# A change to a kernel

A Trainium2 kernel in raw Bass. Each change is traced through the code before it is run; then its result is given, and at the end why.

## The inputs

From the reference program:

~~~python
D_MODEL = 1024
BATCH = 1
SEQ = 512
DEPTH = 2
GRID_W = 64
CTX_LEN = 256
NORM_EPS = 1e-6
HEAD_DIM = D_MODEL // 16
GLA_HEADS = 4
GLA_DV = HEAD_DIM
GLA_DK = HEAD_DIM // 2
GLA_GATE_RANK = 16
GLA_TAU = 16.0
GLA_CHUNK = 64
NAT_HEADS = 4
NAT_DH = HEAD_DIM
NAT_WIN_R = 8
NAT_WIN_C = 16
DIFF_HEADS = 4
DIFF_DH = HEAD_DIM
Q_BLOCK = 128
ROPE_BASE = 10000.0
PEER_HEADS = 8
PEER_NKEYS = 128
PEER_EXPERTS = PEER_NKEYS * PEER_NKEYS
PEER_QDIM = 128
PEER_HALF = PEER_QDIM // 2
PEER_TOPK = 16
PEER_TOKEN_BLOCK = 128
GLA_WIDTH = GLA_HEADS * GLA_DV
NAT_WIDTH = NAT_HEADS * NAT_DH
DIFF_WIDTH = DIFF_HEADS * 2 * DIFF_DH
MIX_WIDTH = GLA_WIDTH + NAT_WIDTH + DIFF_WIDTH
PROJ_SIZES = (GLA_HEADS * GLA_DK, GLA_HEADS * GLA_DK, GLA_WIDTH, GLA_WIDTH, GLA_GATE_RANK, GLA_GATE_RANK,
              NAT_WIDTH, NAT_WIDTH, NAT_WIDTH, DIFF_WIDTH, DIFF_WIDTH, DIFF_WIDTH)
PROJ_WIDTH = sum(PROJ_SIZES)
kernel_name = "hybrid_gla_natten_diffattn_peer_dit"
def setup_inputs(seed: int = 0) -> dict:
    key = jax.random.key(seed)
    ks = jax.random.split(key, 21)
    D = D_MODEL
    def nrm(k, shape, s):
        return jax.random.normal(k, shape, jnp.float32) * s
    return {
        "x": nrm(ks[0], (BATCH, SEQ, D), 1.0),
        "c": nrm(ks[1], (BATCH, D), 1.0),
        "ctx": nrm(ks[2], (BATCH, CTX_LEN, D), 1.0),
        "c_ctx": nrm(ks[3], (D,), 1.0),
        "ada_w": nrm(ks[4], (DEPTH, D, 6 * D), 0.5 * D ** -0.5),
        "ada_b": nrm(ks[5], (DEPTH, 6 * D), 0.01),
        "norm1_g": 1.0 + nrm(ks[6], (DEPTH, D), 0.02),
        "norm2_g": 1.0 + nrm(ks[7], (DEPTH, D), 0.02),
        "w_in": nrm(ks[8], (DEPTH, D, PROJ_WIDTH), D ** -0.5),
        "gla_gate_up": nrm(ks[9], (DEPTH, 2, GLA_GATE_RANK, GLA_HEADS * GLA_DK), GLA_GATE_RANK ** -0.5),
        "gla_gate_b": 1.0 + nrm(ks[10], (DEPTH, 2, GLA_HEADS * GLA_DK), 0.1),
        "gla_norm_g": 1.0 + nrm(ks[11], (DEPTH, GLA_WIDTH), 0.02),
        "nat_rpb": nrm(ks[12], (DEPTH, NAT_HEADS, 2 * NAT_WIN_R - 1, 2 * NAT_WIN_C - 1), 0.1),
        "diff_lambda": nrm(ks[13], (DEPTH, 4, DIFF_DH), 0.1),
        "diff_norm_g": 1.0 + nrm(ks[14], (DEPTH, DIFF_WIDTH), 0.02),
        "w_out": nrm(ks[15], (DEPTH, MIX_WIDTH, D), MIX_WIDTH ** -0.5),
        "peer_wq": nrm(ks[16], (DEPTH, D, PEER_HEADS * PEER_QDIM), D ** -0.5),
        "peer_subkeys": nrm(ks[17], (DEPTH, 2, PEER_NKEYS, PEER_HALF), PEER_HALF ** -0.5),
        "peer_u": nrm(ks[18], (DEPTH, PEER_EXPERTS, D), D ** -0.5),
        "peer_v": nrm(ks[19], (DEPTH, PEER_EXPERTS, D), PEER_HEADS ** -0.5),
        "final_g": 1.0 + nrm(ks[20], (D,), 0.02),
    }
def setup_inputs(seed=0):
    import zlib
    import numpy as np
    out = dict(_drawn_inputs(seed))
    spreads = {}
    factors = {'ada_b': 3.184,
     'norm1_g': 5.821,
     'norm2_g': 15.387,
     'gla_gate_b': 5.074,
     'gla_norm_g': 8.0,
     'nat_rpb': 8.0,
     'diff_lambda': 5.866,
     'diff_norm_g': 37.867,
     'final_g': 8.747}
    for name, (base, spread) in spreads.items():
        noise = np.random.default_rng([zlib.crc32(name.encode()), seed]).standard_normal(out[name].shape)
        drawn = base * np.exp(spread * noise) if base else spread * noise
        out[name] = jnp.asarray(drawn.astype(out[name].dtype))
    for name, factor in factors.items():
        out[name] = (out[name] * factor).astype(out[name].dtype)
    return out
~~~

## The kernel

This version passes the check below. Parts that the changes do not touch are left out, as marked.

~~~python
from contextlib import ExitStack
from math import exp as _exp
import numpy as np
import concourse.bass as bass
from concourse import mybir
ALU = mybir.AluOpType
ACT = mybir.ActivationFunctionType
F32 = mybir.dt.float32
U8 = mybir.dt.uint8
U32 = mybir.dt.uint32
AX_X = mybir.AxisListType.X
P = 128
# ... lines 13 to 31 left out
LEVEL_GROUPS = [LEVELS[0:4], LEVELS[4:7]]
# ... lines 33 to 46 left out
def shape_constants():
# ... lines 48 to 64 left out
    return {
        "rope": rope.reshape(SEQ, 128), "levels": levels.reshape(P, len(LEVELS) * P),
        "small": np.concatenate([np.eye(P, dtype=np.float32), block, window, iota], axis=1),
# ... lines 68 to 107 left out
class Chain:
    def __init__(self, eng, sem):
        self.eng, self.sem, self.count = eng, sem, 0
    def mark(self, ins):
        self.count += 1
        ins.then_inc(self.sem, 1)
        return self.count
# ... lines 115 to 137 left out
def setup(nc, m, PR, HT, first_w, scratch):
    with Stage(nc, "setup") as st:
# ... lines 140 to 148 left out
        tr = st.ps("tr", [P, 512])
# ... lines 150 to 156 left out
        with nc.Block() as block:
            @block.sync
            def _(sp):
# ... lines 160 to 162 left out
                sp.dma_start(m.small[:, :], m.c_small).then_inc(consts, 16)
# ... lines 164 to 197 left out
            def _(pe):
                pe.wait_ge(silu_ready, 1)
                pe.wait_ge(consts, 16)
                nc.tensor.transpose(tr[:, 0:2 * KD], silu_rows[:], m.small[0:2 * KD, 0:2 * KD]).then_inc(silu_tr, 1)
# ... lines 202 to 217 left out
            def _(dve):
# ... lines 219 to 222 left out
                nc.vector.tensor_copy(m.silu[:].rearrange("p s k -> p (s k)"), tr[:, 0:2 * KD]).then_inc(silu_col, 1)
                dve.wait_ge(consts, 16)
                for strip in range(4):
                    for stream in range(2):
                        one = m.small[32 * strip:32 * strip + 2, 32 * strip + 1 - stream:32 * strip + 2 - stream]
# ... lines 228 to 243 left out
def norm_modulate(nc, m, l, gain, which, t0, t1, HT, st, block, ht, rows_of, H=None, after=None, ready=False):
# ... lines 245 to 248 left out
    tr = st.ps("htr", [P, 2, 2, 512])
# ... lines 250 to 265 left out
    def _(act):
# ... lines 267 to 273 left out
        for i, t in enumerate(tiles):
            act.wait_ge(trs, i + 1)
            nc.scalar.activation(HT[:, 0:4, t * P:(t + 1) * P], tr[:, i % 2, 0].rearrange("p (k n) -> p k n", n=P),
                                 ACT.Copy).then_inc(ev0, 1)
    @block.vector
    def _(dve):
# ... lines 280 to 293 left out
        def evacuate(i):
            t = tiles[i]
            dve.wait_ge(trs, i + 1)
            nc.vector.tensor_copy(HT[:, 4:8, t * P:(t + 1) * P],
                                  tr[:, i % 2, 1].rearrange("p (k n) -> p k n", n=P)).then_inc(ev1, 1)
# ... lines 299 to 323 left out
    def _(pe):
        for i, t in enumerate(tiles):
# ... lines 326 to 329 left out
            for k in range(KD):
                mm = nc.tensor.transpose(tr[:, i % 2, k // 4, (k % 4) * P:(k % 4 + 1) * P],
                                         h[:, i % 2 if own else t, k * P:(k + 1) * P], m.ident)
# ... lines 333 to 518 left out
def build(nc, a, out, stop=None, keep=None):
# ... lines 520 to 523 left out
    m.c_small, m.c_rope, m.c_levels = a["small"], a["rope"], a["levels"]
# ... lines 525 to 527 left out
    with ExitStack() as ctx:
# ... lines 529 to 532 left out
        m.X = sb("X", [P, NT, D])
        m.silu = sb("silu", [P, 2, KD])
        m.ssq = sb("ssq", [P, NT])
        m.first_stat = sb("firststat", [P, 3, NT])
        m.rstat = sb("rstat", [P, 4, NT * HEADS])
        m.small = sb("small", [P, SMALL])
        m.pad = sb("rpbpad", [DEPTH * HEADS * 15, P])
        m.rpb_in = ctx.enter_context(nc.semaphore("rpb_in"))
        m.ident = m.small[:, 0:P]
        m.block = m.small[:, P:P + 256]
        m.window = m.small[:, P + 256:P + 256 + GRID_W]
        m.iota = m.small[:, P + 256 + GRID_W:SMALL]
        m.ug = [ctx.enter_context(nc.semaphore(f"u_rows{i}")) for i in range(RING)]
        m.hg = [ctx.enter_context(nc.semaphore(f"head_rows{i}")) for i in range(HEAD_RING - RING)]
        m.vg = [ctx.enter_context(nc.semaphore(f"v_rows{i}")) for i in range(RING)]
        m.first_w = [ctx.enter_context(nc.semaphore(f"first_w{i}")) for i in range(PROJ_RING[0])]
        m.kept_in = [ctx.enter_context(nc.semaphore(f"kept{i}")) for i in range(len(KEPT_COLUMNS))]
        for l in range(DEPTH):
            layer(nc, m, l, stop, out)
            if stop is not None:
                return
def layer(nc, m, l, stop, out):
    t0 = CT if l == DEPTH - 1 else 0
    with nc.sbuf_tensor(f"Y{l}", [P, NT, D], F32) as Y:
        with nc.sbuf_tensor(f"PR{l}", [P, NT, PROJ], F32) as PR:
            with nc.sbuf_tensor(f"HT{l}", [P, KD, TOK], F32) as HT, nc.sbuf_tensor(f"W{l}", [P, PROJ_RING[l], KD, 512], F32) as w:
                if l == 0:
                    setup(nc, m, PR, HT, w, Y)
                project(nc, m, l, HT, PR, w, Y)
                if stop == "proj":
                    return
            gla(nc, m, l, PR, Y)
            if stop == "gla":
                return
            neighbourhood(nc, m, l, PR, Y)
            if stop == "nat":
                return
            differential(nc, m, l, PR, Y)
            if stop == "diff":
                return
        experts(nc, m, l, t0, Y, out)
def bcast(ap, at, n):
    dims = [list(x) for x in ap.ap]
    return bass.AP(ap.tensor, ap.offset, dims[:at] + [[0, n]] + dims[at:])
def stretch(ap, n):
    dims = [list(x) for x in ap.ap]
    assert dims[-1][1] == 1
    return bass.AP(ap.tensor, ap.offset, dims[:-1] + [[0, n]])
# ... lines 581 to 586 stand in the diff
    tiles = list(range(t0, NT))
    T = len(tiles)
    items = [(n, g) for n in range(T) for g in range(2)]
    BUFS = 3
    copies_by = [sum(len(LEVEL_GROUPS[g]) for _, g in items[:i]) for i in range(len(items) + 1)]
    head_rows = [slice(32 * h, 32 * h + 32) for h in range(HEADS)]
    steps = [(d, n) for n in range(NT - 1) for d in range(2)]
    turns = [[(0, n) for n in range(4)], [(1, n) for n in range(4)], [(0, 4), (1, 4)]]
    with Stage(nc, f"gla{l}") as st:
        KQ = st.sb("KQ", [P, 2, TOK])
        B = st.sb("B", [P, 2, NT, P + 1])
        QW = st.sb("QW", [P, 2, TOK])
        S = st.sb("S", [P, 2, NT, 256])
        up, brow, bcol = st.sb("up", [32, 2, P]), st.sb("brow", [2, P]), st.sb("bcol", [P, 2])
        GT = st.sb("GT", [32, TOK])
        a, e, g = st.sb("a", [P, 2, TOK]), st.sb("e", [P, 2, TOK]), st.sb("g", [P, 2, TOK])
        run_on, tot = st.sb("runon", [P, NT, P + 1]), st.sb("tot", [P, 2, NT])
        KN = st.sb("KN", [P, 2, NT - 1, P])
        warm = st.sb("warm", [P, 1])
        masks = st.sb("masks", [P, len(LEVELS), P], U8)
        F = st.sb("F", [P, BUFS, 2, 4, P])
        logs = F[:, 1:3].rearrange("p b x n i -> p (b x n i)")[:, 0:2 * NT * (P + 1)].rearrange("p (d t s) -> p d t s", d=2, t=NT)
        Q = st.sb("Q", [P, 2, HEADS, P])
        A = st.sb("A", [P, 2, HEADS, P])
        banks = st.ps("banks", [P, 8, 512])
        Z = banks[:, 0:4].rearrange("p (d b) n -> p d (b n)", d=2)
        sc, own, O = banks[:, 0:4], banks[:, 4:6], banks[:, 6:8]
        small, blank, cleared, zeroed, loaded, reset = (st.sem(x) for x in (
            "small", "blank", "cleared", "zeroed", "loaded", "reset"))
        btr, bready, gtrs, gts, ktrs, qtrs, evk, evq = (st.sem(x) for x in (
            "btr", "bready", "gtrs", "gts", "ktrs", "qtrs", "evk", "evq"))
        zs, absz, lows, expz, lns, chain, scans, args = (st.sem(x) for x in (
            "zs", "absz", "lows", "expz", "lns", "chain", "scans", "args"))
        exits, tots, entries, kw, qw, kwtr, kn, upd, us = (st.sem(x) for x in (
            "exits", "tots", "entries", "kw", "qw", "kwtr", "kn", "upd", "us"))
        subs, absd, decays, tables, scs, cps, own_q, owns, own_copied, outs, ev = (st.sem(x) for x in (
            "subs", "absd", "decays", "tables", "scores", "copies", "ownq", "owns", "owncopied", "outs", "ev"))
        first_subs, turned_nat, nat_ev = st.sem("firstsubs"), st.sem("turnednat"), st.sem("natev")
        def nat_bank(c):
            return banks[:, 2 * c:2 * c + 2].rearrange("p b n -> p (b n)")
        def differences(eng, i, last):
            n, grp = items[i]
            t = tiles[n]
            for lv, s in enumerate(LEVEL_GROUPS[grp]):
                for d in range(2):
                    b = B[:, d, t, 1 - d:P + 1 - d].rearrange("p (n a s) -> p n a s", a=2, s=s)
                    border = b[:, :, 0:1, s - 1:s] if d == 0 else b[:, :, 1:2, 0:1]
                    ins = eng.tensor_tensor(halves(F[:, i % BUFS, d, lv], s, 4 * P * (1 - 2 * d)), b,
                                            stretch(bcast(border[:, :, 0], 2, 2), s), ALU.subtract)
            ins.then_inc(last, 1)
        with nc.Block() as block:
            @block.sync
            def _(sp):
                sp.dma_start(brow[:], m.a["gla_gate_b"][l]).then_inc(small, 16)
                sp.wait_ge(blank, 1)
                for d in range(2):
                    sp.dma_start(up[16 * d:16 * d + 16, d], m.a["gla_gate_up"][l, d]).then_inc(small, 16)
# ... lines 644 to 659 left out
            def _(pe):
                def keys_and_queries(first, last):
                    for x, (c0, sem, done) in enumerate(((GK, ktrs, evk), (GQ, qtrs, evq))):
                        if first:
                            pe.wait_ge(done, 1)
                        for t in range(first, last):
                            mm = nc.tensor.transpose(banks[:, 6 + x, (t - first) * P:(t - first + 1) * P], PR[:, t, c0:c0 + P], m.ident)
                        mm.then_inc(sem, 1)
                for half in range(2):
                    for t in range(4 * half, min(4 * half + 4, NT)):
                        mm = nc.tensor.transpose(banks[0:32, 4 + half, (t % 4) * P:(t % 4 + 1) * P], PR[:, t, GG:GG + 32], m.ident)
                    mm.then_inc(gtrs, 1)
                keys_and_queries(0, 4)
                pe.wait_ge(small, 48)
                nc.tensor.transpose(banks[:, 2, 0:2], brow[:], m.small[0:2, 0:2]).then_inc(btr, 1)
                pe.wait_ge(gts, 2)
                for d in range(2):
                    if d:
                        pe.wait_ge(bready, 1)
                    nc.tensor.matmul(Z[:, d, 0:512], up[:, d], GT[:, 0:512], start=True, stop=True)
                    nc.tensor.matmul(Z[:, d, 512:TOK], up[:, d], GT[:, 512:TOK], start=True, stop=True).then_inc(zs, 1)
                keys_and_queries(4, NT)
                if l:
                    pe.wait_ge(m.kept_in[1], 16 * AHEAD)
                for x, c0 in enumerate((NK, NQ)):
                    for c in range(2):
                        if x == 0:
                            pe.wait_ge(lows, c + 1)
                        else:
                            pe.wait_ge(nat_ev, c + 1)
                        for t in range(t0 if x else 0, NT):
                            mm = nc.tensor.transpose(nat_bank(c)[:, t * P:(t + 1) * P], PR[:, t, c0 + c * P:c0 + (c + 1) * P], m.ident)
                        mm.then_inc(turned_nat, 1)
                def own_scores(n):
                    t = tiles[n]
                    pe.wait_ge(own_q, n + 1)
                    if n >= 2:
                        pe.wait_ge(own_copied, n - 1)
                    nc.tensor.matmul(own[:, n % 2], KQ[:, 0, t * P:(t + 1) * P], Q[:, n % 2].rearrange("p h i -> p (h i)"),
                                     start=True, stop=True).then_inc(owns, 1)
                def scores(i):
                    pe.wait_ge(tables, i + 1)
                    if i:
                        pe.wait_ge(cps, copies_by[i])
                    else:
                        pe.wait_ge(nat_ev, 4)
                    for lv in range(len(LEVEL_GROUPS[items[i][1]])):
                        for h, rows in enumerate(head_rows):
                            mm = nc.tensor.matmul(sc[:, h, lv * P:(lv + 1) * P], F[rows, i % BUFS, 0, lv], F[rows, i % BUFS, 1, lv],
                                                  start=True, stop=True)
# ... lines 710 to 718 stand in the diff
                    for h in range(HEADS):
                        mm = nc.tensor.matmul(O[:, n % 2, 64 * h:64 * h + 64], A[:, n % 2, h], PR[:, t, GV + 64 * h:GV + 64 * h + 64],
                                              start=False, stop=h == HEADS - 1, skip_group_check=True)
                    mm.then_inc(outs, 1)
                own_scores(0)
                scores(0)
                for b, turn in enumerate(turns):
                    if b == 0:
                        pe.wait_ge(evk, 2)
                        pe.wait_ge(evq, 2)
                    if b == 2:
                        pe.wait_ge(kn, 1)
                    for i, (d, n) in enumerate(turn):
                        t = orders[d][n]
                        pe.wait_ge(kw, d + 1)
                        src = (g if d == 0 else e)[:, d, t * P:(t + 1) * P]
                        mm = nc.tensor.transpose(banks[:, 6 + b % 2, i * P:(i + 1) * P], src, m.ident)
                    mm.then_inc(kwtr, 1)
                own_scores(1)
                scores(1)
                scores(2)
                own_scores(2)
                pe.wait_ge(cleared, 2)
                for i, (d, n) in enumerate(steps):
                    t = orders[d][n]
                    if i >= 2:
                        pe.wait_ge(us, i - 1)
                    for h, rows in enumerate(head_rows):
                        mm = nc.tensor.matmul(banks[rows, 6 + i % 2, 64 * h:64 * h + 64], KN[:, d, n, rows],
                                              PR[:, t, GV + 64 * h:GV + 64 * h + 64], start=True, stop=True)
                    mm.then_inc(upd, 1)
                scores(3)
                pe.wait_ge(us, len(steps))
                pe.wait_ge(qw, 2)
                for i, (n, grp) in enumerate(items):
                    if i >= 3 and i + 1 < len(items):
                        scores(i + 1)
                    if n >= 2 and grp == 0 and n + 1 < T:
                        own_scores(n + 1)
                    if grp == 1:
                        output(n)
            @block.scalar
            def _(act):
                def keys(first, last):
                    act.wait_ge(ktrs, 1 + (first > 0))
                    nc.scalar.activation(KQ[:, 0, first * P:last * P], banks[:, 6, 0:(last - first) * P], ACT.Copy).then_inc(evk, 1)
                def turned(b):
                    act.wait_ge(kwtr, b + 1)
                    src = banks[:, 6 + b % 2, 0:len(turns[b]) * P].rearrange("p (n i) -> p n i", i=P)
                    into = KN[:, b, 0:4] if b < 2 else KN[:, :, 4]
                    nc.scalar.activation(into, src, ACT.Copy).then_inc(kn, 1)
                nc.scalar.activation(warm[:], m.ident[:, 0:1], ACT.Exp)
                keys(0, 4)
                act.wait_ge(bready, 1)
                for d in range(2):
                    act.wait_ge(zs, d + 1)
                    nc.scalar.activation(a[:, d], Z[:, d, 0:TOK], ACT.Abs, bias=bcol[:, d:d + 1]).then_inc(absz, 1)
                keys(4, NT)
                for d in range(2):
                    act.wait_ge(absz, d + 1)
                    nc.scalar.activation(e[:, d], a[:, d], ACT.Exp, scale=-1.0).then_inc(expz, 1)
                for d in range(2):
                    act.wait_ge(expz, d + 1)
                    nc.scalar.activation(e[:, d], e[:, d], ACT.Ln, bias=1.0).then_inc(lns, 1)
                def by_tile(x):
                    return x.rearrange("p (t s) -> p t s", s=P)
                def decay(i):
                    f = F[:, i % BUFS, :, 0:len(LEVEL_GROUPS[items[i][1]])]
                    if i == 0:
                        act.wait_ge(first_subs, 1)
                    else:
                        act.wait_ge(subs, i)
                    nc.scalar.activation(f, f, ACT.Abs).then_inc(absd, 1)
                    act.wait_ge(absd, i + 1)
                    nc.scalar.activation(f, f, ACT.Exp, scale=-1.0 / TAU).then_inc(decays, 1)
                def own_queries(n):
                    t = tiles[n]
                    if n == 0:
                        act.wait_ge(zeroed, 1)
                        act.wait_ge(evq, 2)
                    if n >= 2:
                        act.wait_ge(owns, n - 1)
                    for h, rows in enumerate(head_rows):
                        ins = nc.scalar.activation(Q[rows, n % 2, h], KQ[rows, 1, t * P:(t + 1) * P], ACT.Copy, scale=2.0)
                    ins.then_inc(own_q, 1)
                def copy_own(n):
                    act.wait_ge(owns, n + 1)
                    if n >= 2:
                        act.wait_ge(outs, n - 1)
                    nc.scalar.activation(A[:, n % 2].rearrange("p h i -> p (h i)"), own[:, n % 2], ACT.Copy).then_inc(own_copied, 1)
                def evacuate(n):
                    act.wait_ge(outs, n + 1)
                    nc.scalar.activation(Y[:, tiles[n], 0:256], O[:, n % 2, 0:256], ACT.Copy).then_inc(ev, 1)
# ... lines 812 to 849 left out
            def _(dve):
                link = Chain(dve, chain)
                def queries(first, last):
                    dve.wait_ge(qtrs, 1 + (first > 0))
                    nc.vector.tensor_scalar(KQ[:, 1, first * P:last * P], banks[:, 7, 0:(last - first) * P], 32 ** -0.5, None,
                                            ALU.mult).then_inc(evq, 1)
                for half in range(2):
                    cols = slice(512 * half, min(512 * half + 512, TOK))
                    dve.wait_ge(gtrs, half + 1)
                    nc.vector.tensor_copy(GT[:, cols], banks[0:32, 4 + half, 0:cols.stop - cols.start]).then_inc(gts, 1)
                dve.wait_ge(btr, 1)
                nc.vector.tensor_copy(bcol[:], banks[:, 2, 0:2]).then_inc(bready, 1)
# ... lines 862 to 887 left out
                def table(i):
                    n, grp = items[i]
                    t = tiles[n]
                    count = len(LEVEL_GROUPS[grp])
                    f = F[:, i % BUFS, :, 0:count]
                    dve.wait_ge(decays, i + 1)
                    nc.vector.tensor_tensor(f, f, bcast(KQ[:, :, t * P:(t + 1) * P], 2, count), ALU.mult).then_inc(tables, 1)
                def state(i):
# ... lines 896 to 901 left out
                    nc.vector.scalar_tensor_tensor(out=S[:, d, n + 1], in0=S[:, d, n], scalar=tot[:, d, orders[d][n]:orders[d][n] + 1],
                                                   in1=banks[:, 6 + i % 2, 0:256], op0=ALU.mult, op1=ALU.add).then_inc(us, 1)
                def copies(i):
# ... lines 905 to 908 left out
                    for lv in range(len(LEVEL_GROUPS[grp])):
                        if lv or grp:
                            dve.wait_ge(cps, copies_by[i] + lv)
                        nc.vector.copy_predicated(A[:, n % 2], bcast(masks[:, 4 * grp + lv], 1, HEADS), sc[:, :, lv * P:(lv + 1) * P]).then_inc(cps, 1)
# ... lines 913 to 930 left out
                for b in range(2):
                    nc.vector.memset(banks[:, 6 + b, 0:256], 0.0).then_inc(cleared, 1)
# ... lines 933 to 942 left out
def neighbourhood(nc, m, l, PR, Y):
# ... lines 944 to 946 left out
    N = 2 * len(pairs)
# ... lines 948 to 953 left out
    with Stage(nc, f"nat{l}") as st:
# ... lines 955 to 961 left out
        banks = st.ps("banks", [P, 8, 512])
        flat = banks[:].rearrange("p b n -> p (b n)")
        S = flat[:, 0:2048].rearrange("p (j n) -> p j n", j=2)
        tr, O = flat[:, 2048:3072], banks[:, 6:8]
# ... lines 966 to 968 left out
        rotary, pchain = st.sem("rotary"), st.sem("pchain")
        biases = [st.sem(f"biases{h}") for h in range(HEADS)]
        with nc.Block() as block:
            @block.sync
            def _(sp):
                for h in range(HEADS):
                    sp.dma_start(bias[:, h].rearrange("p r c -> p (r c)"), m.bias[l, h]).then_inc(biases[h], 16)
                sp.dma_start(rope[:], m.c_rope.rearrange("(t p) c -> p t c", p=P)).then_inc(rotary, 16)
                sp.dma_start(g_gain[:], row_bcast(m.a["gla_norm_g"][l])).then_inc(g_gains, 16)
            @block.gpsimd
            def _(pool):
                link = Chain(pool, pchain)
                pool.wait_ge(rotary, 16)
                for t in range(CT, NT):
                    cos = bcast(rope[:, t - CT, 0:64], 1, 8)
                    sin = rope[:, t - CT, 64:128].rearrange("p (a h f) -> p a h f", a=2, h=2)
                    for c0 in (DQ, DK):
                        x = PR[:, t, c0:c0 + 512]
                        xm = x.rearrange("p (g f) -> p g f", f=64)
                        nc.gpsimd.tensor_tensor(r1[:].rearrange("p (g f) -> p g f", f=64), xm, cos, ALU.mult)
                        for half in range(2):
                            src = x.rearrange("p (g a h f) -> p g a h f", g=8, a=2, h=2)[:, :, :, 1 - half]
                            dst = r2[:].rearrange("p (g a h f) -> p g a h f", g=8, a=2, h=2)[:, :, :, half]
                            ins = nc.gpsimd.tensor_tensor(dst, src, bcast(sin[:, :, half], 1, 8), ALU.mult)
                        link(ins)
                        link(nc.gpsimd.tensor_tensor(x, r1[:], r2[:], ALU.add))
            @block.tensor
            def _(pe):
                def score(p):
                    t, c = pairs[p]
                    pieces = ((0, 512), (512, TOK)) if wide[p] else ((0, CTX),)
                    for a, b in pieces:
                        for j in range(2):
                            if p and a == 0:
                                pe.wait_ge(exps, 2 * p - 1 + j)
                            rows = slice(64 * j, 64 * j + 64)
                            mm = nc.tensor.matmul(S[:, j, a:b].rearrange("p (t n) -> p t n", n=P), Y[rows, t, 768 + c * P:768 + (c + 1) * P],
                                                  Y[rows, a // P:b // P, 512 + c * P:512 + (c + 1) * P], start=True, stop=True)
                    mm.then_inc(scores, 1)
                def output(u):
                    p, j = u // 2, u % 2
                    h = 2 * pairs[p][1] + j
                    pe.wait_ge(eva, u + 1)
                    if j == 0 and p >= 2:
                        pe.wait_ge(oev, p - 1)
                    nk = keys[p] // P
                    for k in range(nk):
                        mm = nc.tensor.matmul(O[:, p % 2, 64 * j:64 * j + 64], AT[:, j, k * P:(k + 1) * P],
# ... lines 1017 to 1027 stand in the diff
                        mm = nc.tensor.transpose(tr[:, k * P:(k + 1) * P], E[:, u % 4, k * P:(k + 1) * P], m.ident)
# ... lines 1029 to 1034 stand in the diff
                def exponentials(u):
                    p, j = u // 2, u % 2
                    r = u % STATS
                    if u >= 4:
                        act.wait_ge(trs, u - 3)
                    act.wait_ge(negs, u + 1)
                    nc.scalar.activation(E[:, u % 4, 0:keys[p]], S[:, j, 0:keys[p]], ACT.Exp, bias=stat[:, r, 1:2], scale=-1.0,
                                         accum_out=stat[:, r, 2:3]).then_inc(exps, 1)
                def evacuate(u):
                    p = u // 2
                    act.wait_ge(trs, u + 1)
                    if u >= 2:
                        act.wait_ge(outs, u - 1)
                    nc.scalar.activation(AT[:, u % 2, 0:keys[p]], tr[:, 0:keys[p]], ACT.Copy).then_inc(eva, 1)
                exponentials(0)
                exponentials(1)
                for p in range(len(pairs)):
                    evacuate(2 * p)
                    if p + 1 < len(pairs):
                        exponentials(2 * p + 2)
                        exponentials(2 * p + 3)
                    evacuate(2 * p + 1)
                    if p == SILU_AT:
                        nc.scalar.activation(g_silu[:, tq:NT], PR[:, tq:NT, GR:GR + 256], ACT.Silu).then_inc(g_silus, 1)
                    if p == ROOT_AT:
                        act.wait_ge(g_mean, 1)
                        nc.scalar.activation(g_stat[:, 2, 0:n_out * HEADS], g_stat[:, 1, 0:n_out * HEADS], ACT.Sqrt).then_inc(g_root, 1)
            @block.vector
            def _(dve):
                def minima(p):
                    t, c = pairs[p]
                    r = 2 * p % STATS
                    dve.wait_ge(scores, p + 1)
                    if not wide[p]:
                        nc.vector.tensor_reduce(stat[:, r:r + 2, 1:2], S[:, :, 0:CTX], AX_X, ALU.min).then_inc(negs, 2)
                        return
                    nc.vector.tensor_reduce(stat[:, r:r + 2, 0:1], S[:, :, 0:CTX], AX_X, ALU.min).then_inc(lows, 1)
                    dve.wait_ge(lows, sum(wide[:p + 1]))
                    first = 6 - 2 * (t - CT)
                    for j in range(2):
                        h = 2 * c + j
                        if sum(wide[:p]) < 2:
                            dve.wait_ge(biases[h], 16)
                        own = S[:, j, CTX:TOK]
                        nc.vector.tensor_tensor_reduce(out=own, in0=own, in1=bias[:, h, first:first + 8].rearrange("p r c -> p (r c)"),
                                                       scale=1.0, scalar=stat[:, r + j, 0:1], op0=ALU.add, op1=ALU.min,
                                                       accum_out=stat[:, r + j, 1:2]).then_inc(negs, 1)
                def invert(p):
# ... lines 1083 to 1085 left out
                def final(p):
# ... lines 1087 to 1090 left out
                    nc.vector.tensor_tensor(Y[:, t, 256 + c * P:256 + (c + 1) * P].rearrange("p (j v) -> p j v", j=2),
                                            O[:, p % 2, 0:P].rearrange("p (j v) -> p j v", j=2),
# ... lines 1093 to 1124 left out
                    if p in G_STEPS:
                        gla_output(G_STEPS.index(p))
                final(len(pairs) - 1)
def differential(nc, m, l, PR, Y):
    maps = 2
    last = l == DEPTH - 1
    CQ = 4
    q0, k0, v0 = DQ, DK, DV
    dv = 128
    y0 = 512
    tq = CT if last else 0
    units = [(t, h) for t in range(tq, NT) for h in range(HEADS)]
    keys = [TOK if t >= CT else CTX for t, _ in units]
    wide = [int(n == TOK) for n in keys]
    N = len(units)
    STATS = 6
    with Stage(nc, f"diff{l}") as st:
        QT, KT = st.sb("QT", [P, CQ, TOK]), st.sb("KT", [P, CQ, TOK])
        E = st.sb("E", [P, 2, maps, TOK])
        AT = st.sb("AT", [P, 2, TOK])
        stat = st.sb("stat", [P, STATS, 16])
        S = st.ps("S", [P, 2, 1024])
        tr = st.ps("tr", [P, 2, 512])
        O = st.ps("O", [P, 2, 512])
        names = ("prep", "evq", "evk", "scores", "negs", "exps", "sums", "chain", "probs", "trs", "eva", "evb", "outs",
                 "oev")
        prep, evq, evk, scores, negs, exps, sums, chain, probs, trs, eva, evb, outs, oev = (st.sem(x) for x in names)
        loads = st.sem("loads")
        lam = st.sb("lam", [P, 4, 64])
        lamv = st.sb("lamv", [P, 8])
        rstat = m.rstat
        sq = st.sb("sq", [P, P])
        lams, lexp = st.sem("lams"), st.sem("lexp")
        with nc.Block() as block:
            @block.sync
            def _(sp):
                sp.dma_start(lam[:].rearrange("p a b -> p (a b)"), row_bcast(
                    m.a["diff_lambda"][l:l + 1].rearrange("l a b -> l (a b)")[0])).then_inc(loads, 16)
            @block.tensor
            def _(pe):
                if l:
                    pe.wait_ge(m.kept_in[2], 16 * AHEAD)
                for t in range(NT):
                    if t >= 2:
                        pe.wait_ge(evq, t - 1)
                        pe.wait_ge(evk, t - 1)
                    for c in range(CQ):
                        mm = nc.tensor.transpose(S[:, t % 2, 512 + c * P:512 + (c + 1) * P], PR[:, t, k0 + c * P:k0 + (c + 1) * P], m.ident)
# ... lines 1173 to 1178 stand in the diff
                    t, c = units[u]
                    pieces = ((0, 512), (512, TOK)) if wide[u] else ((0, CTX),)
                    for a, b in pieces:
                        for j in range(2):
                            if u and a == 0:
                                pe.wait_ge(exps, 2 * u - 1 + j)
                            rows = slice(64 * j, 64 * j + 64)
                            mm = nc.tensor.matmul(S[:, j, a:b], QT[rows, c, t * P:(t + 1) * P], KT[rows, c, a:b], start=True, stop=True)
                            if b == pieces[-1][1]:
                                mm.then_inc(scores, 1)
                def output(u):
                    t, h = units[u]
                    pe.wait_ge(eva, u + 1)
                    if wide[u]:
                        pe.wait_ge(evb, sum(wide[:u + 1]))
                    if u >= 2:
                        pe.wait_ge(oev, u - 1)
                    nk = keys[u] // P
                    for c in range(nk):
                        mm = nc.tensor.matmul(O[:, u % 2, 0:dv], AT[:, u % 2, c * P:(c + 1) * P],
# ... lines 1199 to 1204 stand in the diff
                    pe.wait_ge(probs, u + 1)
                    if u:
                        pe.wait_ge(eva, u)
                        if sum(wide[:u]):
                            pe.wait_ge(evb, sum(wide[:u]))
                    for c in range(keys[u] // P):
                        mm = nc.tensor.transpose(tr[:, c // 4, (c % 4) * P:(c % 4 + 1) * P], E[:, u % 2, 0, c * P:(c + 1) * P], m.ident)
                    mm.then_inc(trs, 1)
                    if u:
                        output(u - 1)
                output(N - 1)
            @block.scalar
            def _(act):
                for t in range(NT):
                    act.wait_ge(prep, t + 1)
                    if t < tq:
                        act.nop().then_inc(evq, 1)
                        continue
                    nc.scalar.activation(QT[:, :, t * P:(t + 1) * P], S[:, t % 2, 0:CQ * P].rearrange("p (c n) -> p c n", n=P),
                                         ACT.Copy, scale=64 ** -0.5).then_inc(evq, 1)
                act.wait_ge(lams, 1)
                nc.scalar.activation(lamv[:, 2:4], lamv[:, 0:2], ACT.Exp).then_inc(lexp, 1)
                def exponentials(u):
                    t, h = units[u]
                    s, r, nk = u % 2, u % STATS, keys[u]
                    if u >= 2:
                        act.wait_ge(trs, u - 1)
                    for j in range(maps):
                        g = maps * u + j
                        act.wait_ge(negs, g + 1)
                        neg = stat[:, r, j:j + 1]
                        nc.scalar.activation(E[:, s, j, 0:nk], S[:, g % 2, 0:nk], ACT.Exp, bias=neg,
                                             accum_out=stat[:, r, 4 + j:5 + j]).then_inc(exps, 1)
                def final(u):
                    t, h = units[u]
                    act.wait_ge(outs, u + 1)
                    factor = stat[:, u % STATS, 8:9]
                    nc.scalar.activation(Y[:, t, y0 + h * dv:y0 + (h + 1) * dv], O[:, u % 2, 0:dv], ACT.Copy, scale=factor)
                    if u:
                        act.wait_ge(oev, u)
                    at = (t - tq) * HEADS + h
                    nc.scalar.activation(sq[:, 0:dv], O[:, u % 2, 0:dv], ACT.Square, scale=factor,
                                         accum_out=rstat[:, 0, at:at + 1]).then_inc(oev, 1)
                exponentials(0)
                for u in range(N):
                    if u + 1 < N:
                        exponentials(u + 1)
                    act.wait_ge(trs, u + 1)
# ... lines 1253 to 1255 left out
                    nc.scalar.activation(AT[:, u % 2, 0:n], tr[:, 0, 0:n], ACT.Copy).then_inc(eva, 1)
                    if u >= 2:
                        final(u - 2)
                final(N - 2)
                final(N - 1)
            @block.vector
            def _(dve):
# ... lines 1263 to 1293 left out
                for u in range(N):
                    combine(u)
                    if u + 1 < N:
                        maxima(u + 1)
                    if wide[u]:
# ... lines 1299 to 1301 left out
                        nc.vector.tensor_copy(AT[:, u % 2, 512:TOK], tr[:, 1, 0:256]).then_inc(evb, 1)
# ... lines 1303 to 1360 left out
def shift_scores(nc, s, sems, first=0, count=PH):
    heads, top = slice(first * TOPK, (first + count) * TOPK), s.top[:, first:first + count]
    nc.vector.tensor_tensor(s.soft[:, heads].rearrange("p (h k) -> p h k", k=TOPK), top, stretch(top[:, :, 0:1], TOPK),
                            ALU.subtract).then_inc(sems.shifted, 1)
def split_places(nc, link, s, first, count):
    heads = slice(first * TOPK, (first + count) * TOPK)
    pos = s.pos[:, first:first + count].rearrange("p h k -> p (h k)")
# ... lines 1368 to 1379 left out
    nc.vector.tensor_copy(s.idxf[:, :, first:first + count], s.idx[:, :, first:first + count])
# ... lines 1381 to 1413 left out
        both = s.chosen[:, first // HH]
# ... lines 1415 to 1424 left out
def soften(nc, dve, link, s, sems, n, place, first=0, count=PH):
    dve.wait_ge(sems.soft, n + 1)
    heads, sums = slice(first * TOPK, (first + count) * TOPK), s.sums[:, :, first:first + count]
# ... lines 1428 to 1450 left out
def softmax_exp(nc, act, s, sems, n, first=0, count=PH):
    heads = slice(first * TOPK, (first + count) * TOPK)
# ... lines 1453 to 1459 left out
def experts(nc, m, l, t0, Y, out):
    tiles = list(range(NT - HIDDEN, NT)) + list(range(CT, NT - HIDDEN)) + list(range(t0, CT))
    T = len(tiles)
# ... lines 1463 to 1483 left out
    with Stage(nc, f"experts{l}") as st:
# ... lines 1485 to 1515 left out
        tr, mod = pair[:, 0], pair[:, 1]
# ... lines 1517 to 1570 left out
        def query_banks(i):
            return [tr, mod] if i == 0 else [mod, mod]
# ... lines 1573 to 1589 left out
        home, turn_of, before, last_in = [], [], [], {}
# ... lines 1591 to 1607 left out
        with nc.Block() as block:
            @block.gpsimd
            def _(pool):
# ... lines 1611 to 1626 left out
                for q, (j, first, count) in enumerate(segs):
                    for k in range(count):
# ... lines 1629 to 1636 left out
                    for e in range(count):
# ... lines 1638 to 1642 left out
                for e in range(SLOTS - PLACES, SLOTS):
                    _, done, count = place_of(v_number(len(segs) - 1, e))
                    pool.wait_ge(done, count)
# ... lines 1646 to 1685 left out
            def _(act):
# ... lines 1687 to 1699 left out
                def queries(i, banks=(0, 1)):
                    for b in banks:
# ... lines 1702 to 1781 left out
                def spread_weights(q):
                    j, first, count = segs[q]
# ... lines 1784 to 1786 left out
                    slots = slice(first, first + count)
# ... lines 1788 to 1790 left out
                    if count == HALF:
                        act.wait_ge(zeroed, 1)
                        for h in range(2):
                            at = s.pairs[HALF * h:HALF * h + HALF]
                            into = bass.AP(at.tensor, at.offset + 16 * h, [[RING * D, HALF], [16 * 32, GROUP], [33, 16]])
                            ins = nc.scalar.activation(into, tr[HALF * h:HALF * h + HALF, P:2 * P].rearrange(
                                "p (c h g) -> p c h g", c=GROUP, h=2)[:, :, h], ACT.Copy)
                    else:
                        act.wait_ge(zeroed, 2)
                        for c in range(GROUP):
                            into = bass.AP(s.spread.tensor, s.spread.offset + c * 32 * 32, [[RING * D, P], [33, 32]])
                            ins = nc.scalar.activation(into, tr[:, P + 32 * c:P + 32 * c + 32], ACT.Copy)
# ... lines 1803 to 1842 left out
            def _(pe):
                def transposes(kind, i):
# ... lines 1845 to 1850 left out
                    for k in range(KD):
                        if kind == "y" and k == KD // 2:
                            pe.wait_ge(normed, i + 1)
                        mm = nc.tensor.transpose(turn[:, k // 4, (k % 4) * P:(k % 4 + 1) * P],
                                                 Y[:, tiles[i], k * P:(k + 1) * P], m.ident)
# ... lines 1856 to 1868 left out
                def late_transposes(i):
# ... lines 1870 to 1874 left out
                    for k in range(KD):
                        mm = nc.tensor.transpose(pair[:, k // 4, (k % 4) * P:(k % 4 + 1) * P],
                                                 Y[:, tiles[i], k * P:(k + 1) * P], m.ident)
                    mm.then_inc(late_turns, 1)
                def queries(i, banks=(0, 1)):
# ... lines 1880 to 1884 left out
                    for b, bank in enumerate(query_banks(i)):
                        if b not in banks:
# ... lines 1887 to 1891 left out
                        for c in range(4):
                            h = 4 * b + c
                            for k in range(KD):
                                mm = nc.tensor.matmul(bank[:, c * P:(c + 1) * P], wq[:, k, h * P:(h + 1) * P],
# ... lines 1896 to 1910 left out
                def turn_experts(q):
# ... lines 1912 to 1914 left out
                    nc.tensor.transpose(tr[:, 0:P], s.chosen[:, q if q < 2 else segs[q][0] % 2], m.ident).then_inc(etr, 1)
                transposes("y", 0)
                pe.wait_ge(key_in, 16)
                nc.tensor.transpose(ps[:, 0, 0:NKEYS], s.cand[:, 0:NKEYS], m.ident).then_inc(ytrs, 1)
# ... lines 1919 to 1943 left out
                def next_turn(i):
# ... lines 1945 to 1951 left out
                    for k in range(KD):
                        mm = nc.tensor.transpose(ps[:, k // 4, (k % 4) * P:(k % 4 + 1) * P], next_h[:, k * P:(k + 1) * P], m.ident)
# ... lines 1954 to 2002 left out
                def turn_weights(q):
# ... lines 2004 to 2007 left out
                    nc.tensor.transpose(tr[:, P:2 * P], s.w[:], m.ident).then_inc(wtr, 1)
                def weighted_sum(q, g):
                    j, first, count = segs[q]
# ... lines 2011 to 2019 left out
                    placed = s.pairs if count == HALF else s.spread
                    for half in range(2):
                        for c in range(GROUP):
                            e = column(q, g * GROUP + c)
                            mm = nc.tensor.matmul(acc[32 * c:32 * c + 32, 0, half], placed[:, e * 32:e * 32 + 32],
                                                  place_of(v_number(q, g * GROUP + c))[0][:, 512 * half:512 * half + 512],
                                                  start=g == 0 and first == 0, stop=g == count // GROUP - 1 and first + count == SLOTS)
                    mm.then_inc(sums, 1)
                for q, (j, first, count) in enumerate(segs):
# ... lines 2029 to 2033 left out
                    for g in range(count // GROUP):
# ... lines 2035 to 2037 left out
            def _(dve):
# ... lines 2039 to 2122 left out
                def turn_ids(q):
                    dve.wait_ge(etr, q + 1)
                    if segs[q][2] == SLOTS:
                        nc.vector.tensor_copy(s.turned[:, q % 2], tr[:, 0:P]).then_inc(turned, 1)
                        return
                    for h in range(2):
                        part = slice(HALF * h, HALF * h + HALF)
                        ins = nc.vector.tensor_copy(s.turned[part, q % 2, 0:HALF].rearrange("p (c g) -> p c g", c=GROUP),
                                                    tr[part, 0:P].rearrange("p (c h g) -> p c h g", c=GROUP, h=2)[:, :, h])
# ... lines 2132 to 2144 left out
                def weigh(q):
                    j, first, count = segs[q]
# ... lines 2147 to 2150 left out
                    gate, gelu = s.gate[:, j % 2, first:first + count], s.gelu[:, first:first + count]
                    if count == SLOTS:
# ... lines 2153 to 2184 left out
                for q, (j, first, count) in enumerate(segs):
                    adding = add_out(j - 1) if j else iter(())
                    for k in range(count):
# ... lines 2188 to 2244 left out
~~~

## The check

Each version is built for the chip and then run in the instruction-level simulator with its race detector on. The run must end, and the outputs must be finite and agree with the reference within bounds. A version can fail by a data race, a semaphore race, a deadlock, NaN or inf, wrong values, a read of memory that it has not written, or a refusal by the build. The simulator fills memory that was never written with NaN and refuses most reads of bytes that still belong to an earlier tile.

## Change 1, to the kernel above

~~~diff
--- before.py
+++ after.py
@@ -581,6 +581,9 @@
 def halves(ap, s, apart):
     (step, count), (one, n) = [list(x) for x in ap.ap]
     return bass.AP(ap.tensor, ap.offset, [[step, count], [2 * s, n // (2 * s)], [s + apart, 2], [one, s]])
+def unread(nc, m, bank, count):
+    for _ in range(count):
+        nc.tensor.matmul(bank, m.ident, m.small[:, 0:256], start=True, stop=True)
 def gla(nc, m, l, PR, Y):
     t0 = CT if l == DEPTH - 1 else 0
     orders = [[0, 1, 2, 3, 4, 5], [1, 0, 5, 4, 3, 2]]
@@ -710,9 +713,11 @@
                     mm.then_inc(scs, 1)
                 def output(n):
                     t = tiles[n]
-                    pe.wait_ge(cps, copies_by[2 * n + 2])
                     if n >= 2:
                         pe.wait_ge(ev, n - 1)
+                    if n >= T - 2:
+                        unread(nc, m, O[:, n % 2, 0:256], 2)
+                    pe.wait_ge(cps, copies_by[2 * n + 2])
                     for d in range(2):
                         nc.tensor.matmul(O[:, n % 2, 0:256], QW[:, d, t * P:(t + 1) * P], S[:, d, orders[d].index(t)],
                                          start=d == 0, stop=False, skip_group_check=True)
@@ -1017,11 +1022,16 @@
                                               PR[:, k, NV + h * 64:NV + (h + 1) * 64], start=k == 0, stop=k == nk - 1)
                     mm.then_inc(outs, 1)
                 score(0)
+                unread(nc, m, O[:, 1, 0:256], 4)
                 for u in range(N):
                     p, j = u // 2, u % 2
                     if j == 0 and p + 1 < len(pairs):
                         score(p + 1)
+                    if u == 0:
+                        unread(nc, m, O[:, 1, 0:256], 2)
                     pe.wait_ge(exps, u + 1)
+                    if u >= N - 2:
+                        unread(nc, m, banks[:, 0, 0:256], 2)
                     if u:
                         pe.wait_ge(eva, u)
                     for k in range(keys[p] // P):
@@ -1029,6 +1039,7 @@
                     mm.then_inc(trs, 1)
                     if u:
                         output(u - 1)
+                unread(nc, m, banks[:, 0, 0:256], 2)
                 output(N - 1)
             @block.scalar
             def _(act):
@@ -1173,6 +1184,7 @@
                     for c in range(CQ if t >= tq else 0):
                         mm = nc.tensor.transpose(S[:, t % 2, c * P:(c + 1) * P], PR[:, t, q0 + c * P:q0 + (c + 1) * P], m.ident)
                     mm.then_inc(prep, 1)
+                    unread(nc, m, tr[:, 1, 0:256], 1)
                 pe.wait_ge(evq, NT)
                 pe.wait_ge(evk, NT)
                 def score(u):
@@ -1199,6 +1211,7 @@
                                               PR[:, c, v0 + h * dv:v0 + (h + 1) * dv], start=c == 0, stop=c == nk - 1)
                     mm.then_inc(outs, 1)
                 score(0)
+                unread(nc, m, tr[:, 1, 0:256], 3)
                 for u, (t, h) in enumerate(units):
                     if u + 1 < N:
                         score(u + 1)
~~~

### Trace

1. The hunks in order.
- New helper `unread(nc, m, bank, count)`: `count` fp32 matmuls, stationary `m.ident`, moving `m.small[:, 0:256]`, `start=True, stop=True`, no semaphore.
- `gla` `output(n)`: the `cps` wait moves below the `ev` wait. For `n >= T - 2`, two dummies go into `O[:, n % 2, 0:256]` (bank 6 or 7).
- `neighbourhood` PE: four dummies into `O[:, 1, 0:256]` (bank 7) after `score(0)`, and two more at `u == 0`. Two go into `banks[:, 0, 0:256]` at `u = N-2` and `N-1`, after the `exps` wait, and two more before `output(N - 1)`.
- `differential` PE: one dummy into `tr[:, 1, 0:256]` per preparation tile, and three after `score(0)`.

2. Is the helper's matmul legal, and are its operands written? `m.ident = m.small[:, 0:P]` is 128x128, and the moving slice is 128x256. Each output is [128, 256] fp32, 1024 bytes, starting at column 0 of a 512-column bank, so it stays within the one-bank rule that the Trainium skill's PSUM page gives. `m.small` is `[P, SMALL]`, and `SMALL` exceeds 256 because `m.block` alone ends at column P+256. The bytes come from `sp.dma_start(m.small[:, :], m.c_small).then_inc(consts, 16)`, and PE waits `consts` for 16 in setup before its first transpose. No printed line writes `m.small` again. The helper is a module-level function, and every call has `nc` and `m` in scope.

3. Does a dummy disturb a signal? Each of `mm.then_inc(prep, 1)`, `mm.then_inc(trs, 1)` and `mm.then_inc(outs, 1)` attaches to a handle bound before or after the helper, which returns nothing and rebinds nothing. The counts of `prep`, `trs`, `outs`, `exps` and `cps` are therefore unchanged.

4. In `gla`, can the dummy overwrite a result not yet evacuated? Layer 0 has T = 6 tiles (`orders` names six), so n = 4 and 5. Layer 1 starts at CT = 256/128 = 2, so T = 4 and n = 2 and 3. All of these satisfy `n >= 2`, so `pe.wait_ge(ev, n - 1)` precedes the dummy. For n = 4 it waits ev >= 3, which means tiles 0, 1 and 2 are evacuated, and tile 2 was the previous owner of O[:, 0]. For n = 5 it waits ev >= 4, covering tile 3 in O[:, 1]. For n = 2 it waits ev >= 1, covering tile 0. `evacuate` increments `ev` on the ACT instruction that reads the bank, so the read has completed.

5. Other users of banks 6 and 7 in `gla` are the key and query transposes, the turned weights, the cleared memsets and the state updates. PE passes `pe.wait_ge(us, len(steps))` before the item loop, and the state instruction that reads `banks[:, 6 + i % 2, 0:256]` is the one that increments `us`. The earlier users are followed by PE writes to these banks that already needed them finished. ACT may be reading O[:, (n-1) % 2] at this time, but that is the other bank, so there is no collision.

6. Could moving the `cps` wait deadlock? For n = 4 PE first blocks on ev >= 3, which needs outs >= 3, from `output(2)`, issued earlier. The old code blocked on both waits before its first output matmul, and the dummies signal nobody. The set of conditions before the real matmuls is the same, and `cps` still precedes the reads of `A`.

7. Do dummy values enter the sum? The first real matmul has `start=d == 0` and covers columns 0:256. The PSUM page says such a matmul clears the bits and overwrites, and the TensorE page says matmuls start and complete in program order. The dummy product is replaced before d = 1 and the four head matmuls add to it. The previous group ended on `stop=h == HEADS - 1` and has been evacuated. How the group check treats that stop on 64 columns is not shown, and no printed line makes it an error.

8. In `neighbourhood`, bank 7 early: who touches it? `S` is flat 0:2048 (banks 0 to 3), `tr` is 2048:3072 (banks 4 and 5) and `O` is banks 6 and 7. O[:, 1] belongs to odd p. Its first real writer is `output(2)`, called at u = 3, later on PE. The first reader is the DVE `final(1)`, after those outputs. `final(0)` reads O[:, 0], bank 6. All six dummies precede u = 3 in the queue, and `start=k == 0` overwrites them.

9. Could bank 7 still be under evacuation by ACT from `gla` when the stage starts? The question needs an order between stages. In `differential`, PE transposes `PR[:, t, k0 + ...]` at t = 0 with no wait on the GpSimd rotation of those columns in `neighbourhood`, whose semaphore is `pchain`. The passing code thus depends on the engines meeting at the end of a Block. The same meeting puts `gla`'s evacuations before these dummies. `Stage` itself is left out.

10. The riskiest place is bank 0 in the tail, since it holds scores. At u = N-2, p is the last pair and j = 0, so `p + 1 < len(pairs)` is false and no later score is written. The last `score` was issued at u = N-4. `pe.wait_ge(exps, u + 1)` gives exps >= N-1, so `exponentials(N-2)` has finished with `S[:, 0, 0:keys]`, banks 0 and 1. Unit N-1 reads S[:, 1], banks 2 and 3.

11. Might DVE still be in bank 0? `minima(p)` reduces `S[:, :, 0:CTX]` and, when wide, waits for `lows` before the add for j = 0, which increments `negs`. A narrow pair increments `negs` by 2 after its single reduce. `exponentials(N-2)` waits negs >= N-1, so all of DVE's accesses to bank 0 come before it. Only the j = 1 add may remain, at columns 256:768 of S[:, 1], banks 2 and 3. At u = N-1 exps >= N, so S is spent; the post-loop dummies follow. The parts of the DVE program left out are not printed, but the scores have no further printed reader.

12. In `differential`, S takes four banks, and `tr` and `O` two each; eight in all. `tr[:, 1]` is written by transposes with c >= 4 of a wide unit and read by the `evb` copy. The preparation dummies and the three after `score(0)` come before unit 0's transposes on the same queue, and no copy of `tr` can run before `trs`. Each transpose of the preparation goes to S, a different bank. Transposes overwrite, so no dummy value reaches `AT`: a wide unit writes c = 4 and 5, columns 0:256, exactly the range copied. DVE preparation is partly left out.

13. Do the tail dummies outlive their tensor? Each set is followed by a signalled matmul (`output(N - 1)` or the group in `output(n)`), and matmuls complete in program order. In the preparation they are followed by unit work.

14. Weighing: every dummy lands in a bank whose last reader is already awaited or whose first real use comes later on PE, and every real use overwrites. The riskiest new access is bank 0 at u = N-2, closed by `pe.wait_ge(exps, u + 1)` and the absence of a later `score`. A small doubt remains over unseen group checks and omitted DVE lines. The forecast is that the version passes.

Verdict before the run: it passes the check (chance of passing: 91 in 100).

### Result

The version passed the check. It also gave the right result on a Trainium2 chip.

## Why change 1 passed

A near version failed with a data race:

~~~text
PsumBankConflict: PSUM bank conflict (core 0): PE WRITE(gla0_banks) and the earlier Activation READ(gla0_banks) both use PSUM bank 7, partitions 0-31, and nothing orders them: the earlier instruction is Activation instruction #175 and engine PE is only synchronized with Activation instructions through #171.
Prior Instruction I-2041 : ACT Activation wait:S[gla0_outs]>=4 out=[dt.float32@Y0_set+3072:[[6144, 128], [1, 256]]] in=[dt.float32@gla0_banks_set+3584:[[4096, 128], [1, 256]], 0, 1, 0] func=ActivationFunctionType.Copy  update:S[gla0_ev]++1
[cut]
~~~

From that version to this one:

~~~diff
--- before.py
+++ after.py
@@ -714,7 +714,9 @@
                 def output(n):
                     t = tiles[n]
-                    pe.wait_ge(cps, copies_by[2 * n + 2])
                     if n >= 2:
                         pe.wait_ge(ev, n - 1)
+                    if n >= T - 2:
+                        unread(nc, m, O[:, n % 2, 0:256], 2)
+                    pe.wait_ge(cps, copies_by[2 * n + 2])
                     for d in range(2):
                         nc.tensor.matmul(O[:, n % 2, 0:256], QW[:, d, t * P:(t + 1) * P], S[:, d, orders[d].index(t)],
@@ -760,6 +762,4 @@
                         own_scores(n + 1)
                     if grp == 1:
-                        if n >= T - 2:
-                            unread(nc, m, banks[:, 7, 0:256], 2)
                         output(n)
             @block.scalar
~~~

It could most easily have broken at the `gla` dummies, which write a bank that Activation evacuates. `O` is `banks[:, 6:8]`, so `O[:, n % 2, 0:256]` is bank 6 or 7. In layer 0, T = 6 and the dummies come at n = 4 and 5. `pe.wait_ge(ev, n - 1)` now stands before them: ev >= 3 covers tile 2, the last owner of bank 6, and ev >= 4 covers tile 3, the last owner of bank 7.

The near version wrote `banks[:, 7, 0:256]` at both n, before calling `output(n)` and so before that wait. The message's Activation read waits outs >= 4, reads offset 3584 = 7 x 512 and writes Y0 at 3072 = 3 x 1024: `evacuate(3)`. At n = 4, PE had waited only ev >= 2, in `output(3)`. The PE write is likely the n = 4 dummy; the message does not name it. The change of bank matters there: behind ev >= 3 a bank 7 write would still lack tile 3 (not run). At n = 5 both versions write bank 7, and there the moved wait matters: the near version had waited only ev >= 3, in `output(4)`, and ev >= 4 covers tile 3.

The deciding rule is in the code and the message: a write to a bank must be ordered after another engine's last read of the same bank and partitions, here by a wait. The Trainium skill states the bank collision rule for the chip. The simulator pass does not settle the chip; the separate chip run gave the right result.

The trace in hindsight. The forecast was right. Step 4 decided it: ev >= 3 at n = 4 covers tiles 0 to 2, and ev >= 4 at n = 5 covers tile 3. Step 5 noted that Activation may still read the other bank, which is the near version's failure if the write is the n = 4 dummy. Step 9 is false in one detail: the rotation runs over `range(CT, NT)`, so tile 0 is not rotated; its point holds at t = 2, where PE waits only `evq` and `evk`. Step 14 ranked bank 0 in `neighbourhood` riskiest; the near run broke in `gla`, at a place that step 4 had closed. Step 9 rests on the left-out `Stage`, and steps 11, 12 and 14 on left-out Vector lines. The pass settles, in the simulator, step 7's doubt about the group check and step 9's doubt about the order between stages.

To carry over. When an added matmul writes an alternating PSUM bank, find that bank's last reader and count the wait that stands before the new write; a wait that covers one bank of the pair need not cover the other.
